# Reworked start-up of the first feed-forward block: warm-up matmuls, split weight loads, and an explicit per-step order for weight conversion, modulation and matmuls

A Trainium2 kernel in Tile, reviewed for correctness before it was run.

## The reference

~~~python
import math
import jax, jax.numpy as jnp
from jax import lax
import numpy as np
D_MODEL = 1024
BATCH = 1
SEQ = 256
DEPTH = 2
D_FF = 2816
DN_ALPHA = (2.0 * DEPTH) ** 0.25
DN_BETA = (8.0 * DEPTH) ** -0.25
LN_EPS = 1e-5
N_MOD = 9
RG_WIDTH = D_MODEL
RG_BLOCKS = 16
RG_BLOCK = RG_WIDTH // RG_BLOCKS
CONV_W = 4
RG_C = 8.0
GLA_HEADS = 4
GLA_DK = (D_MODEL // 2) // GLA_HEADS
GLA_DV = D_MODEL // GLA_HEADS
GLA_RANK = 16
GLA_TAU = 16.0
GLA_CHUNK = 64
EVEN_SPLITS = (RG_WIDTH, RG_WIDTH, GLA_HEADS * GLA_DK, GLA_HEADS * GLA_DK,
               GLA_HEADS * GLA_DV, GLA_HEADS * GLA_DV, GLA_RANK)
EVEN_OFFSETS = tuple(int(o) for o in np.cumsum(EVEN_SPLITS)[:-1])
EVEN_IN = sum(EVEN_SPLITS)
EVEN_MIX = RG_WIDTH + GLA_HEADS * GLA_DV
MLA_HEADS = 8
MLA_NOPE = 128
MLA_ROPE = 64
MLA_V = 128
MLA_Q_RANK = 256
MLA_KV_RANK = 128
MLA_QBLOCK = 128
ROPE_THETA = 10000.0
ODD_IN = MLA_Q_RANK + MLA_KV_RANK + MLA_ROPE
N_EVEN = (DEPTH + 1) // 2
N_ODD = DEPTH // 2
kernel_name = "hybrid_rglru_gla_mla_macaron_deepnorm_adaln"
F32 = jnp.float32
def layer_norm(x, g, b):
    xf = x.astype(F32)
    mu = jnp.mean(xf, -1, keepdims=True)
    var = jnp.mean(jnp.square(xf - mu), -1, keepdims=True)
    return ((xf - mu) * lax.rsqrt(var + LN_EPS) * g + b).astype(x.dtype)
def rms_norm(x, g):
    xf = x.astype(F32)
    return (xf * lax.rsqrt(jnp.mean(xf * xf, -1, keepdims=True) + LN_EPS) * g).astype(x.dtype)
def modulate(x, shift, scale):
    return x * (1 + scale[:, None, :]) + shift[:, None, :]
def deepnorm_residual(x, f, gate, g, b, weight=1.0):
    return layer_norm(DN_ALPHA * x + weight * (1 + gate[:, None, :]) * f, g, b)
def swiglu(u, w_in, w_out):
    gate, up = jnp.split(u @ w_in, 2, axis=-1)
    return (jax.nn.silu(gate) * up) @ w_out
def causal_depthwise_conv(x, w, b):
    C = x.shape[-1]
    y = lax.conv_general_dilated(x, w[:, None, :], window_strides=(1,),
                                 padding=[(CONV_W - 1, 0)],
                                 dimension_numbers=('NWC', 'WIO', 'NWC'),
                                 feature_group_count=C)
    return y + b
def rg_lru(x, w_a, b_a, w_x, b_x, lam):
    B_, S, C = x.shape
    xb = x.reshape(B_, S, RG_BLOCKS, RG_BLOCK)
    r = jax.nn.sigmoid(jnp.einsum('bsni,nij->bsnj', xb, w_a).reshape(B_, S, C) + b_a)
    i = jax.nn.sigmoid(jnp.einsum('bsni,nij->bsnj', xb, w_x).reshape(B_, S, C) + b_x)
    log_a = -RG_C * r.astype(F32) * jax.nn.softplus(-lam.astype(F32))
    a = jnp.exp(log_a)
    u = jnp.sqrt(-jnp.expm1(2.0 * log_a)) * (i * x).astype(F32)
    def combine(left, right):
        a1, b1 = left
        a2, b2 = right
        return a1 * a2, a2 * b1 + b2
    _, h = lax.associative_scan(combine, (a, u), axis=1)
    return h.astype(x.dtype)
def gla_chunked(q, k, v, log_alpha):
    B_, S, H, DK = q.shape
    DV = v.shape[-1]
    C = GLA_CHUNK
    N = S // C
    def chunk(t):
        return t.astype(F32).reshape(B_, N, C, H, t.shape[-1]).transpose(0, 1, 3, 2, 4)
    qc, kc, vc = chunk(q), chunk(k), chunk(v)
    bc = jnp.cumsum(chunk(log_alpha), axis=3)
    b_last = bc[..., -1:, :]
    q_dec = qc * jnp.exp(bc)
    k_inv = kc * jnp.exp(-bc)
    k_end = kc * jnp.exp(b_last - bc)
    mask = jnp.tril(jnp.ones((C, C), dtype=bool))
    scores = jnp.where(mask, jnp.einsum('bnhid,bnhjd->bnhij', q_dec, k_inv), 0.0)
    o_intra = jnp.einsum('bnhij,bnhjv->bnhiv', scores, vc)
    def step(state, inp):
        q_n, k_n, v_n, dec_n = inp
        o = jnp.einsum('bhcd,bhdv->bhcv', q_n, state)
        state = dec_n[..., None] * state + jnp.einsum('bhcd,bhcv->bhdv', k_n, v_n)
        return state, o
    s0 = jnp.zeros((B_, H, DK, DV), F32)
    xs = (q_dec.swapaxes(0, 1), k_end.swapaxes(0, 1), vc.swapaxes(0, 1),
          jnp.exp(b_last[..., 0, :]).swapaxes(0, 1))
    _, o_inter = lax.scan(step, s0, xs)
    o = o_intra + o_inter.swapaxes(0, 1)
    return o.transpose(0, 1, 3, 2, 4).reshape(B_, S, H, DV)
def even_mixer(u, w_in, conv_w, conv_b, rg_wa, rg_ba, rg_wx, rg_bx, rg_lam,
               gla_wa2, gla_ba, gla_norm_g, w_out):
    B_, S, _ = u.shape
    xa, ga, q, k, v, g, za = jnp.split(u @ w_in, EVEN_OFFSETS, axis=-1)
    xa = causal_depthwise_conv(xa, conv_w, conv_b)
    ya = rg_lru(xa, rg_wa, rg_ba, rg_wx, rg_bx, rg_lam) * jax.nn.gelu(ga)
    log_alpha = jax.nn.log_sigmoid((za @ gla_wa2 + gla_ba).astype(F32)) / GLA_TAU
    o = gla_chunked(q.reshape(B_, S, GLA_HEADS, GLA_DK) * (GLA_DK ** -0.5),
                    k.reshape(B_, S, GLA_HEADS, GLA_DK),
                    v.reshape(B_, S, GLA_HEADS, GLA_DV),
                    log_alpha.reshape(B_, S, GLA_HEADS, GLA_DK))
    yb = rms_norm(o, gla_norm_g).reshape(B_, S, GLA_HEADS * GLA_DV).astype(u.dtype) * jax.nn.silu(g)
    return jnp.concatenate([ya, yb], axis=-1) @ w_out
def rope_tables(positions):
    half = MLA_ROPE // 2
    freqs = ROPE_THETA ** (-jnp.arange(half, dtype=F32) / half)
    ang = positions.astype(F32)[..., None] * freqs
    return jnp.cos(ang)[:, :, None, :], jnp.sin(ang)[:, :, None, :]
def apply_rope(x, cos, sin):
    half = MLA_ROPE // 2
    x1, x2 = x[..., :half].astype(F32), x[..., half:].astype(F32)
    return jnp.concatenate([x1 * cos - x2 * sin, x2 * cos + x1 * sin], -1).astype(x.dtype)
def causal_block_attention(q, k, v):
    B_, S, H, Dqk = q.shape
    scale = Dqk ** -0.5
    nblk = S // MLA_QBLOCK
    qb = q.reshape(B_, nblk, MLA_QBLOCK, H, Dqk).swapaxes(0, 1)
    key_idx = jnp.arange(S)
    def one_block(args):
        q_blk, blk = args
        s = jnp.einsum('bqhd,bkhd->bhqk', q_blk, k).astype(F32) * scale
        q_idx = blk * MLA_QBLOCK + jnp.arange(MLA_QBLOCK)
        s = jnp.where(key_idx[None, :] <= q_idx[:, None], s, -jnp.inf)
        p = jax.nn.softmax(s, axis=-1).astype(v.dtype)
        return jnp.einsum('bhqk,bkhd->bqhd', p, v)
    o = lax.map(one_block, (qb, jnp.arange(nblk)))
    return o.swapaxes(0, 1).reshape(B_, S, H, v.shape[-1])
def odd_mixer(u, positions, w_in, q_norm_g, w_q_up, kv_norm_g, w_kv_up, w_out):
    B_, S, _ = u.shape
    cq, ckv, k_pe = jnp.split(u @ w_in, [MLA_Q_RANK, MLA_Q_RANK + MLA_KV_RANK], axis=-1)
    q = (rms_norm(cq, q_norm_g) @ w_q_up).reshape(B_, S, MLA_HEADS, MLA_NOPE + MLA_ROPE)
    kv = (rms_norm(ckv, kv_norm_g) @ w_kv_up).reshape(B_, S, MLA_HEADS, MLA_NOPE + MLA_V)
    q_nope, q_pe = q[..., :MLA_NOPE], q[..., MLA_NOPE:]
    k_nope, v = kv[..., :MLA_NOPE], kv[..., MLA_NOPE:]
    cos, sin = rope_tables(positions)
    q_pe = apply_rope(q_pe, cos, sin)
    k_pe = apply_rope(k_pe[:, :, None, :], cos, sin)
    q = jnp.concatenate([q_nope, q_pe], -1)
    k = jnp.concatenate([k_nope, jnp.broadcast_to(k_pe, (B_, S, MLA_HEADS, MLA_ROPE))], -1)
    o = causal_block_attention(q, k, v)
    return o.reshape(B_, S, MLA_HEADS * MLA_V) @ w_out
def setup_inputs(seed: int = 0) -> dict:
    key = jax.random.key(seed)
    ks = iter(jax.random.split(key, 40))
    nrm = lambda shape, s: jax.random.normal(next(ks), shape, F32) * s
    x = jax.random.normal(next(ks), (BATCH, SEQ, D_MODEL), F32)
    c = jax.random.normal(next(ks), (BATCH, D_MODEL), F32)
    offs = jax.random.randint(next(ks), (BATCH, 1), 0, 1024, dtype=jnp.int32)
    positions = jnp.arange(SEQ, dtype=jnp.int32)[None, :] + offs
    mod_w = nrm((DEPTH, D_MODEL, N_MOD * D_MODEL), 0.1 * D_MODEL ** -0.5)
    mod_b = nrm((DEPTH, N_MOD * D_MODEL), 0.01)
    ffn_in = nrm((DEPTH, 2, D_MODEL, 2 * D_FF), D_MODEL ** -0.5)
    ffn_out = nrm((DEPTH, 2, D_FF, D_MODEL), DN_BETA * D_FF ** -0.5)
    ln_g = 1.0 + nrm((DEPTH, 3, D_MODEL), 0.02)
    ln_b = nrm((DEPTH, 3, D_MODEL), 0.02)
    even_w_in = nrm((N_EVEN, D_MODEL, EVEN_IN), D_MODEL ** -0.5)
    conv_w = nrm((N_EVEN, CONV_W, RG_WIDTH), CONV_W ** -0.5)
    conv_b = nrm((N_EVEN, RG_WIDTH), 0.01)
    rg_wa = nrm((N_EVEN, RG_BLOCKS, RG_BLOCK, RG_BLOCK), RG_BLOCK ** -0.5)
    rg_ba = nrm((N_EVEN, RG_WIDTH), 0.01)
    rg_wx = nrm((N_EVEN, RG_BLOCKS, RG_BLOCK, RG_BLOCK), RG_BLOCK ** -0.5)
    rg_bx = nrm((N_EVEN, RG_WIDTH), 0.01)
    a_c = jax.random.uniform(next(ks), (N_EVEN, RG_WIDTH), F32, 0.9, 0.999)
    a0 = a_c ** (1.0 / RG_C)
    rg_lam = jnp.log(a0) - jnp.log1p(-a0)
    gla_wa2 = nrm((N_EVEN, GLA_RANK, GLA_HEADS * GLA_DK), GLA_RANK ** -0.5)
    gla_ba = nrm((N_EVEN, GLA_HEADS * GLA_DK), 0.1)
    gla_norm_g = 1.0 + nrm((N_EVEN, GLA_DV), 0.02)
    even_w_out = nrm((N_EVEN, EVEN_MIX, D_MODEL), DN_BETA * EVEN_MIX ** -0.5)
    odd_w_in = nrm((N_ODD, D_MODEL, ODD_IN), D_MODEL ** -0.5)
    q_norm_g = 1.0 + nrm((N_ODD, MLA_Q_RANK), 0.02)
    w_q_up = nrm((N_ODD, MLA_Q_RANK, MLA_HEADS * (MLA_NOPE + MLA_ROPE)), MLA_Q_RANK ** -0.5)
    kv_norm_g = 1.0 + nrm((N_ODD, MLA_KV_RANK), 0.02)
    w_kv_up = nrm((N_ODD, MLA_KV_RANK, MLA_HEADS * (MLA_NOPE + MLA_V)), MLA_KV_RANK ** -0.5)
    odd_w_out = nrm((N_ODD, MLA_HEADS * MLA_V, D_MODEL), DN_BETA * (MLA_HEADS * MLA_V) ** -0.5)
    return {"x": x, "c": c, "positions": positions, "mod_w": mod_w, "mod_b": mod_b,
            "ffn_in": ffn_in, "ffn_out": ffn_out, "ln_g": ln_g, "ln_b": ln_b,
            "even_w_in": even_w_in, "conv_w": conv_w, "conv_b": conv_b,
            "rg_wa": rg_wa, "rg_ba": rg_ba, "rg_wx": rg_wx, "rg_bx": rg_bx, "rg_lam": rg_lam,
            "gla_wa2": gla_wa2, "gla_ba": gla_ba, "gla_norm_g": gla_norm_g,
            "even_w_out": even_w_out, "odd_w_in": odd_w_in, "q_norm_g": q_norm_g,
            "w_q_up": w_q_up, "kv_norm_g": kv_norm_g, "w_kv_up": w_kv_up,
            "odd_w_out": odd_w_out}
def reference(x, c, positions, mod_w, mod_b, ffn_in, ffn_out, ln_g, ln_b,
              even_w_in, conv_w, conv_b, rg_wa, rg_ba, rg_wx, rg_bx, rg_lam,
              gla_wa2, gla_ba, gla_norm_g, even_w_out, odd_w_in, q_norm_g,
              w_q_up, kv_norm_g, w_kv_up, odd_w_out):
    c_act = jax.nn.silu(c)
    for l in range(DEPTH):
        mod = c_act @ mod_w[l] + mod_b[l]
        sh1, sc1, g1, sh2, sc2, g2, sh3, sc3, g3 = jnp.split(mod, N_MOD, axis=-1)
        f = swiglu(modulate(x, sh1, sc1), ffn_in[l, 0], ffn_out[l, 0])
        x = deepnorm_residual(x, f, g1, ln_g[l, 0], ln_b[l, 0], 0.5)
        u = modulate(x, sh2, sc2)
        if l % 2 == 0:
            e = l // 2
            m = even_mixer(u, even_w_in[e], conv_w[e], conv_b[e], rg_wa[e], rg_ba[e],
                           rg_wx[e], rg_bx[e], rg_lam[e], gla_wa2[e], gla_ba[e],
                           gla_norm_g[e], even_w_out[e])
        else:
            o = l // 2
            m = odd_mixer(u, positions, odd_w_in[o], q_norm_g[o], w_q_up[o],
                          kv_norm_g[o], w_kv_up[o], odd_w_out[o])
        x = deepnorm_residual(x, m, g2, ln_g[l, 1], ln_b[l, 1])
        f = swiglu(modulate(x, sh3, sc3), ffn_in[l, 1], ffn_out[l, 1])
        x = deepnorm_residual(x, f, g3, ln_g[l, 2], ln_b[l, 2], 0.5)
    return x
_drawn_inputs = setup_inputs
def setup_inputs(seed=0):
    import zlib
    import numpy as np
    out = dict(_drawn_inputs(seed))
    spreads = {}
    factors = {'mod_b': 5.637,
     'conv_b': 8.0,
     'rg_ba': 46.861,
     'rg_bx': 22.554,
     'gla_wa2': 3.566,
     'gla_ba': 8.0,
     'gla_norm_g': 8.0,
     'q_norm_g': 8.0,
     'kv_norm_g': 8.0}
    for name, (base, spread) in spreads.items():
        noise = np.random.default_rng([zlib.crc32(name.encode()), seed]).standard_normal(out[name].shape)
        drawn = base * np.exp(spread * noise) if base else spread * noise
        out[name] = __import__('jax').numpy.asarray(drawn.astype(out[name].dtype))
    for name, factor in factors.items():
        out[name] = (out[name] * factor).astype(out[name].dtype)
    return out
~~~

## The kernel before

This version passed the check below.

Parts that the change does not touch are left out, as marked.

~~~python
import math
from contextlib import ExitStack
import numpy as np
import concourse.bass as bass
import concourse.tile as tile
from concourse import mybir
from concourse.masks import make_identity
from concourse._compat import with_exitstack
F32 = mybir.dt.float32
F32R = mybir.dt.float32r
BF16 = mybir.dt.bfloat16
I32 = mybir.dt.int32
I8 = mybir.dt.int8
AF = mybir.ActivationFunctionType
DVE, ACT, PE = mybir.EngineType.DVE, mybir.EngineType.Activation, mybir.EngineType.PE
ALU = mybir.AluOpType
MULT, ADD, SUB, MAX, MIN = ALU.mult, ALU.add, ALU.subtract, ALU.max, ALU.min
P = 128
DM = 1024
KD = DM // P
SEQ = 256
DEPTH = 2
DFF = 2816
NJ = DFF // P
ALPHA = (2.0 * DEPTH) ** 0.25
EPS = 1e-5
RG_C = 8.0
NMOD = 9
CONV_W = 4
RB = 4
GH, GDK, GDV, GRANK, GC = 4, 128, 256, 16, 64
MH, NOPE, ROPE, MV = 8, 128, 64, 128
QR, KVR = 256, 128
SLAB = 16
GRP = 8
KSPLIT = 4
GRPE = 4
EARLY = 1
SH, SC, GT = 0, 1, 2
PRE, PREU = 4, 1
UOFF = 100
GOFF = 150
LPOOL = 5
LVEC = (5, 7)
LOUT = (1, 3, 5, 6, 7)
GLATE = 30
PAUSE = False
EOFF = 60
RAWSLABS = 1
NWARM = 12
FROW = 272
PADS = (128, 64, 416, 352)
def early(l, s):
    if s != 1:
        return [] if (l, s) == (0, 0) else [(("ffn_in", l, s // 2), half * NJ + j) for j in range(EARLY) for half in range(2)]
    if l % 2 == 0:
        return [(("even_in",), f) for f in range(2)]
    return [(("odd_in",), f) for f in ("ckv", "cq0", "cq1", "kp")]
def early_plan(l, s):
    for m, f in early(l, s):
        for k in range(KD):
            yield m, k, f
def ffn_passes(l, i):
    if early(l, 2 * i):
        return [(range(EARLY, EARLY + GRPE), range(KD))]
    a, b = range(GRP), range(GRP, 2 * GRP)
    return [(a, range(KSPLIT)), (b, range(KD)), (a, range(KSPLIT, KD))]
def ffn_plan(l, i):
    m = ("ffn_in", l, i)
    passes = ffn_passes(l, i)
    for g, ks in passes:
        for k in ks:
            for j in g:
                for half in range(2):
                    yield m, k, half * NJ + j
    for j in range(max(g.stop for g, _ in passes), NJ):
        for half in range(2):
            for k in range(KD):
                yield m, k, half * NJ + j
    for f in range(KD):
        for k in range(NJ):
            yield ("ffn_out", l, i), k, f
EVEN_STEPS = "dvRkqOASPga"
EVEN_FIRST = ["za", 20] + list(range(2, 8))
def even_plan():
# ... lines 86 to 89 left out
    for step in EVEN_STEPS:
        if step == "v":
            for half in range(2):
                for k in range(KD):
                    for c in range(4):
                        yield m, k, 24 + 4 * half + c
        for f in {"k": range(21, 24), "q": range(16, 20), "g": range(32, 40), "a": range(8, 16)}.get(step, ()):
            for k in range(KD):
# ... lines 98 to 105 left out
Q_ORDER = [("pe", 0), ("n", 0), ("n", 1), ("pe", 1), ("n", 2), ("n", 3), ("pe", 2), ("n", 4), ("n", 5),
           ("pe", 3), ("n", 6), ("n", 7)]
def odd_plan():
# ... lines 109 to 112 left out
    for kind, i in Q_ORDER:
        for key in [("n", i)] if kind == "n" else [("pe", i), ("pesw", i)]:
            for k in range(2):
                yield ("q_up",), k, key
# ... lines 117 to 119 left out
def full_plan():
    out = []
    for l in range(DEPTH):
        for s in range(3):
            SUBS.append([len(out)])
            out += list(early_plan(l, s))
            out += list(ffn_plan(l, s // 2) if s != 1 else even_plan() if l % 2 == 0 else odd_plan())
            SUBS[-1].append(len(out))
    return out
SUBS = []
PLAN = full_plan()
NSLAB = (len(PLAN) + SLAB - 1) // SLAB
COLS = {}
def _col(name, n):
    COLS[name] = (sum(c for _, c in COLS.values()), n)
_col("mod_b", DEPTH * NMOD * KD)
_col("ln_g", DEPTH * 3 * KD)
_col("ln_b", DEPTH * 3 * KD)
# ... lines 138 to 148 left out
NCOL = sum(c for _, c in COLS.values())
MOD_NEED = [[(0, 0), (0, 1)], [(0, 2), (0, 3), (0, 4)], [(0, 5), (0, 6), (0, 7)],
            [(0, 8), (1, 0), (1, 1)], [(1, 2), (1, 3), (1, 4)], [(1, 5), (1, 6), (1, 7)],
            [(1, 8)]]
def mod_plan():
    out = []
    for vecs in MOD_NEED:
        if len(vecs) == 2:
            out += [(l, v, j) for j in range(KD) for l, v in vecs]
        else:
            out += [(l, v, j) for l, v in vecs for j in range(KD)]
    return out
MODS = mod_plan()
NMODSLAB = len(MODS) // 2
def mod_targets():
    first = FIRST_MODS
    out, done = list(first), first[-1]
    for (a, b), n, skip in zip(SUBS, SHARE, SKIP):
        a, b = max(a // SLAB + skip, len(first)), b // SLAB - ENDGAP
        while len(out) < a:
            out.append(done)
        out += [done + int(math.ceil(n * (i + 1 - a) / (b - a))) for i in range(a, b)]
        done += n
    out += [NMODSLAB] * (NSLAB - len(out))
    return out
FIRST_MODS = (1, 2, 3, 4, 4, 4, 5, 5, 6, 7, 8, 8)
SHARE = (13, 11, 18, 18, 0, 4)
SKIP = (12, 14, 6, 6, 3, 8)
ENDGAP = 1
MOD_TARGETS = mod_targets()
@with_exitstack
def trunk_kernel(ctx: ExitStack, tc: tile.TileContext, xT, cvec, pos, wst, modw, colsd,
# ... lines 181 to 183 left out
    const = ctx.enter_context(tc.tile_pool(name="const", bufs=1))
    wraw = ctx.enter_context(tc.tile_pool(name="wraw", bufs=6))
    whi = ctx.enter_context(tc.tile_pool(name="whi", bufs=5))
    pads = [ctx.enter_context(tc.tile_pool(name="pad0", bufs=1))]
    wlo = ctx.enter_context(tc.tile_pool(name="wlo", bufs=5))
    pads.append(ctx.enter_context(tc.tile_pool(name="pad1", bufs=1)))
    main = ctx.enter_context(tc.tile_pool(name="main", bufs=1))
    wk = ctx.enter_context(tc.tile_pool(name="wk", bufs=2))
    pads.append(ctx.enter_context(tc.tile_pool(name="pad2", bufs=1)))
    ps_mm = ctx.enter_context(tc.tile_pool(name="ps_mm", bufs=6, space=bass.MemoryType.PSUM))
    ps_ax = ctx.enter_context(tc.tile_pool(name="ps_ax", bufs=2, space=bass.MemoryType.PSUM))
# ... lines 195 to 198 left out
    def T(pl, shape, dt=F32, tag=None, **kw):
        return pl.tile(shape, dt, tag=tag, name=nm(tag), **kw)
    def skip(pl, n, i):
        if n:
            pool.memset(T(pl, [P, n // 4], tag=f"skip{i}"), 0.0)
    for i, n in enumerate(PADS[:3]):
        skip(pads[i], n, i)
    def mmps():
        return T(ps_mm, [P, 512], tag="mm")
    def axps():
        return T(ps_ax, [P, 512], tag="ax")
    crow = T(main, [1, DM], tag="flat0")
    sync.dma_start(crow, cvec)
    cact = T(const, [P, DM], tag="cact")
    cols = T(const, [P, NCOL], tag="cols")
    def col(name, i, n=1):
        o = COLS[name][0]
        return cols[:, o + i:o + i + n]
    def constant(value, shape, tag):
        t = T(const, shape, tag=tag)
        pool.memset(t, value)
        return t
    ones_dm = constant(1.0 / DM, [P, P], "ones_dm")
    ones_p = constant(1.0 / P, [P, P], "ones_p")
    one_row = constant(1.0, [1, P], "one_row")
    ones_r = T(const, [P, P], F32R, tag="ones_r")
    act.activation(ones_r, ones_p, AF.Copy)
    eps_c = constant(EPS, [P, 1], "eps_c")
    one_c = constant(1.0, [P, 1], "one_c")
    ident = T(const, [P, P], tag="ident")
    make_identity(nc, ident)
    class Stream:
        RAW = 4
        HS = SLAB // 2
        AHEAD = 4
        def __init__(self):
            self.pos = 0
            self.raw = {}
            self.conv = {}
            self.ndma = 0
            self.nconv = 0
            self.nmod = 0
            self.todo = []
            self.behind = None
            self.pause = False
            self.modcols = {}
        def dma_to(self, n):
            while self.ndma < min(n, NSLAB):
                s = self.ndma
                self.mods_to(self.mod_target(s))
                t = T(wraw, [P, SLAB * P], tag="wraw")
                for h in range(1 if s else 2):
                    W2 = Stream.HS * P
                    sl = slice(0, 2 * W2) if s else slice(h * W2, (h + 1) * W2)
                    self.last_dma = sync.dma_start(t[:, sl], wst[s, :, sl])
                self.raw[s] = t
                self.ndma += 1
        def conv_to(self, n):
            self.dma_to((n - 1) // 2 + Stream.RAW)
            W2 = Stream.HS * P
            while self.nconv < min(n, 2 * NSLAB):
                s = self.nconv
                if s < 2 * RAWSLABS:
                    self.conv[s] = (self.raw[s // 2][:, (s % 2) * W2:(s % 2 + 1) * W2], None)
                    if s % 2:
                        self.raw.pop(s // 2)
                    self.nconv += 1
                    continue
                hi = T(whi, [P, W2], F32R, tag="whi")
                lo = T(wlo, [P, W2], F32R, tag="wlo")
                raw = self.raw[s // 2][:, (s % 2) * W2:(s % 2 + 1) * W2]
                act.activation(hi, raw, AF.Copy)
                i = vec.tensor_tensor(lo, raw, hi.bitcast(F32), SUB)
                if self.behind is not None:
                    queue_behind(i, self.behind)
                self.conv[s] = (hi, lo)
                if s % 2:
                    self.raw.pop(s // 2)
                self.nconv += 1
                if self.todo and not self.pause and self.todo[0][2] <= s // 2:
                    self.reduce()
                    if len(self.todo) > 4 and self.todo[0][2] <= s // 2:
                        self.reduce()
        def next(self, *keys):
            n = len(keys)
            assert tuple(PLAN[self.pos:self.pos + n]) == keys, (PLAN[self.pos], keys)
            s, o = divmod(self.pos, Stream.HS)
            assert o + n <= Stream.HS
            if o == 0:
                self.conv_to(s + 1 + Stream.AHEAD)
                self.conv.pop(s - 1, None)
            self.pos += n
            hi, lo = self.conv[s]
            sl = slice(o * P, (o + n) * P)
            return hi[:, sl], None if lo is None else lo[:, sl]
        def mod_target(self, s):
            return MOD_TARGETS[s]
        def mods_to(self, n):
            while self.nmod < n:
                t = T(wraw, [P, 2, DM], tag="wraw")
                if self.nmod:
                    sync.dma_start(t, modw[self.nmod])
                else:
                    sync.dma_start(t[:, 0, :], modw[0, :, 0])
                    sync.dma_start(cols, colsd)
                    sync.dma_start(t[:, 1, :], modw[0, :, 1])
                if self.nmod < KD:
                    sync.dma_start(x0[:, self.nmod, :], xT[:, self.nmod, :])
                self.todo += [(2 * self.nmod + q, t[:, q, :], self.ndma) for q in range(2)]
                self.nmod += 1
        def reduce(self):
            i, t, _ = self.todo.pop(0)
            l, v, j = MODS[i]
            if (l, v) not in self.modcols:
                self.modcols[(l, v)] = T(const, [P, KD], tag=f"mod{l}_{v}")
            junk = T(wk, [P, DM], BF16, tag="junk", bufs=1)
            i = vec.tensor_tensor_reduce(junk, t, cact, 1.0, col("mod_b", (l * NMOD + v) * KD + j),
                                         MULT, ADD, self.modcols[(l, v)][:, j:j + 1])
            if self.behind is not None:
                queue_behind(i, self.behind)
        def mod(self, l, v):
            last = max(i for i, q in enumerate(MODS) if q[:2] == (l, v))
            self.mods_to(1 + last // 2)
            while self.todo and self.todo[0][0] <= last:
                self.reduce()
            return self.modcols[(l, v)]
    x0 = T(main, [P, KD, SEQ], tag="yy")
    W = Stream()
    def mm3(ps, wt, mv, start, stop, shared=False):
        hi, lo = wt
        if lo is None:
            pe.matmul(ps, hi, mv, start=start, stop=stop, skip_group_check=shared)
            return
        mh, ml = mv
        pe.matmul(ps, hi, mh, start=start, stop=False, skip_group_check=shared)
        pe.matmul(ps, hi, ml, start=False, stop=False, skip_group_check=shared)
        pe.matmul(ps, lo, mh, start=False, stop=stop, skip_group_check=shared)
    def queue_behind(i, j):
        tc.add_manual_dep(i.ins, j.ins.name, mybir.DependencyInfo(
            mybir.DependencyClass.NoSync, mybir.DependencyReason.DATA), reason="order")
    class Tables:
        def __init__(self):
            self.users = []
            self.load = None
        def use(self, name):
            self.load = act.preload_act_table_set(name)
            for i in self.users:
                queue_behind(self.load, i)
            self.users = [self.load]
        def __call__(self, out, in_, func, **kw):
            i = act.activation(out, in_, func, **kw)
            queue_behind(i, self.load)
            self.users.append(i)
            return i
    ta = Tables()
    ta.use("silu_and_others")
    for i in range(2):
        ps = mmps()
        pe.matmul(ps, one_row, crow[:, i * 512:(i + 1) * 512], start=True, stop=True)
        ta(cact[:, i * 512:(i + 1) * 512], ps, AF.Silu)
    ps = mmps()
    for i in range(NWARM):
        pe.matmul(ps[:, :P], ident, ones_dm, start=True, stop=True)
    def split(src, hi, lo):
        act.activation(hi, src, AF.Copy)
        return vec.tensor_tensor(lo, src, hi.bitcast(F32), SUB)
    uhi = T(main, [P, KD, SEQ], F32R, tag="uhi")
    ulo = T(main, [P, KD, SEQ], F32R, tag="ulo")
    ax = T(main, [P, KD, SEQ], tag="ax")
    def flat(q, dt=F32):
        return T(main, [P, KD * FROW], dt, tag=f"flat{q}")
    def u(k):
        return uhi[:, k, :], ulo[:, k, :]
    cosT = T(const, [P, SEQ], tag="cosT")
    sinT = T(const, [P, SEQ], tag="sinT")
    def rope_tables():
        pi = T(wk, [P, SEQ], I32, tag="shift", bufs=1)
        sync.dma_start(pi, pos.broadcast_to([P, SEQ]))
        r = T(wk, [P, SEQ], tag="v", bufs=1)
        n = T(wk, [P, SEQ], tag="t", bufs=1)
        vec.tensor_copy(r, pi)
        vec.tensor_scalar(r, r, col("freq", 0), None, MULT)
        magic = 1.5 * 2.0 ** 23
        for e in (12, 0):
            two_pi = 2.0 * math.pi * 2.0 ** e
            parts, rest = [], two_pi
            for _ in range(4):
                b = 2.0 ** (math.floor(math.log2(rest)) - 7)
                parts.append(math.floor(rest / b) * b)
                rest -= parts[-1]
            parts.append(float(np.float32(rest)))
            vec.tensor_scalar(n, r, 1.0 / two_pi, magic, MULT, ADD)
            vec.tensor_scalar(n, n, magic, None, SUB)
            for p in parts:
                vec.scalar_tensor_tensor(r, n, -p, r, MULT, ADD)
        vec.tensor_scalar(r, r, math.pi, -math.pi, MIN, MAX)
        hp = T(const, [P, 1], tag="hp")
        vec.memset(hp, math.pi / 2)
        act.activation(n, r, AF.Abs)
        ta(sinT, r, AF.Sin, scale=col("sign", 0))
        ta(cosT, n, AF.Sin, scale=-1.0, bias=hp)
    scp0 = T(const, [P, KD], tag="scp0")
    W.dma_to(1)
    first_done = set()
    def first_u(k):
        if k in first_done:
            return
        first_done.add(k)
        W.mods_to(k + 1)
        while W.todo and W.todo[0][0] < 2 * k + 2:
            W.reduce()
        kk = slice(k, k + 1)
        sc0, sh0 = W.modcols[(0, SC)], W.modcols[(0, SH)]
        vec.tensor_scalar(scp0[:, kk], sc0[:, kk], 1.0, None, ADD)
        ut = T(wk, [P, SEQ], tag="ut")
        act.activation(ut, x0[:, k, :], AF.Identity, bias=sh0[:, kk], scale=scp0[:, kk])
        if k < RAWSLABS:
            u_raw[k] = ut
        else:
            vec.tensor_scalar(uhi[:, k, :], x0[:, k, :], scp0[:, kk], sh0[:, kk], MULT, ADD)
            u_last[0] = vec.tensor_tensor(ulo[:, k, :], ut, uhi[:, k, :].bitcast(F32), SUB)
            first_ax(k)
    u_raw = {}
    u_last = [None]
    def first_ax(k):
        act.mul(ax[:, k, :], x0[:, k, :], ALPHA)
    class Boundary:
        def __init__(self, l, s, weight):
            ta.use("abs_reciprocal_sqrt_and_small")
            self.next_table = "silu_and_others" if s != 0 else \
                "natural_log_exp_and_others" if l % 2 == 0 else "abs_reciprocal_sqrt_and_small"
            self.l, self.s, self.weight = l, s, weight
            self.values = None
            self.done = set()
            g = W.mod(l, 3 * s + GT)
            self.gate = T(wk, [P, KD], tag="gate")
            vec.tensor_scalar(self.gate, g, 1.0, weight, ADD, MULT)
            self.y = T(main, [P, KD, SEQ], tag="yy")
            self.acc = T(wk, [P, 2, SEQ], tag="acc", bufs=1)
            o = (l * 3 + s) * KD
            self.g, self.b = col("ln_g", o, KD), col("ln_b", o, KD)
            self.last = l == DEPTH - 1 and s == 2
            if not self.last:
                nl, ns = (l, s + 1) if s < 2 else (l + 1, 0)
                sc, sh = W.mod(nl, 3 * ns + SC), W.mod(nl, 3 * ns + SH)
                self.A = T(wk, [P, KD], tag="A")
                self.B = T(wk, [P, KD], tag="B")
# ... lines 446 to 453 left out
                vec.tensor_scalar(self.hA, self.A, -0.5, None, MULT)
                self.next = (nl, ns)
                self.ya = [flat(q, F32R)[:, :KD * (SEQ + 2)].rearrange("p (k c) -> p k c", k=KD) for q in range(2)]
                hi, lo = self.ya
                for c, a in ((SEQ, self.A), (SEQ + 1, self.B)):
                    act.activation(hi[:, :, c], a, AF.Copy)
                    vec.tensor_tensor(lo[:, :, c], a, hi[:, :, c].bitcast(F32), SUB)
        def scaled(self, f):
            if not self.last:
                hi, lo = (t[:, f, :SEQ] for t in self.ya)
                y, a = self.y[:, f, :], self.A[:, f:f + 1]
                act.activation(hi, y, AF.Identity, scale=a)
                vec.scalar_tensor_tensor(lo, y, a, hi.bitcast(F32), MULT, SUB)
        def shift_out(self):
            y = self.y[:, 0, :]
            yr = T(wk, [P, SEQ], F32R, tag="shift", bufs=1)
            with tc.high_priority():
                act.activation(yr, y, AF.Copy)
            sp = axps()
            pe.matmul(sp[:, :SEQ], ones_r, yr, start=True, stop=True)
            shift = T(wk, [P, SEQ], tag="shift", bufs=1)
            with tc.high_priority():
                act.activation(shift, sp[:, :SEQ], AF.Copy)
                for a, b in ((1, 2), (2, 5), (5, KD)):
                    vec.tensor_tensor(ax[:, a:b, :], ax[:, a:b, :],
                                      shift.rearrange("p (o s) -> p o s", o=1).broadcast_to([P, b - a, SEQ]), SUB)
                    if a == 1:
                        vec.tensor_tensor(y, y, shift, SUB)
                        ysq = T(wk, [P, SEQ], tag="ysq")
                        act.activation(ysq, y, AF.Square)
                self.scaled(0)
            self.p0 = (y, ysq)
        def tile_out(self, f, ps):
            y = self.y[:, f, :]
            with tc.high_priority():
# ... lines 489 to 493 left out
                if f < KD - 1:
                    p = self.p0 if f == 1 else (self.acc[:, 0, :], self.acc[:, 1, :])
                    vec.tensor_tensor(self.acc[:, 0, :], p[0], y, ADD)
                    vec.tensor_tensor(self.acc[:, 1, :], p[1], ysq, ADD)
# ... lines 498 to 500 left out
        def stats(self, y, ysq):
            mp, qp = axps(), axps()
            mean, e2 = mp[:, :SEQ], qp[:, :SEQ]
            pe.matmul(mean, ones_dm, self.acc[:, 0, :], start=True, stop=False)
            pe.matmul(e2, ones_dm, self.acc[:, 1, :], start=True, stop=False)
            pe.matmul(mean, ones_dm, y, start=False, stop=True)
            pe.matmul(e2, ones_dm, ysq, start=False, stop=True)
            def center(k):
                vec.tensor_tensor(self.y[:, k, :], self.y[:, k, :], mean, SUB)
            odd_next = not self.last and self.next[1] == 1 and self.next[0] % 2
            with tc.high_priority(), tc.manual_schedule(engines={DVE, ACT}):
                v = T(wk, [P, SEQ], tag="v", bufs=1)
                act.activation(v, mean, AF.Square)
                msb = T(wk, [P, SEQ], tag="mean", bufs=1)
                act.activation(msb, mean, AF.Copy)
                if self.last:
                    for k in range(LPOOL, KD):
                        pool.tensor_tensor(self.y[:, k, :], self.y[:, k, :], msb, SUB)
                vec.tensor_tensor(v, e2, v, SUB)
                for k in range(PRE):
                    center(k)
# ... lines 522 to 530 left out
                W.behind = rlast
                W.pause = PAUSE
            self.center = center
            if not odd_next:
                for k in range(PREU):
                    self.u(k)
            self.values = []
            for m, f in early(*self.next):
                ps = mmps()
                for k in range(KD):
                    mm3(ps[:, :SEQ + 2], W.next((m, k, f)), [t[:, k, :] for t in self.ya], k == 0, k == KD - 1)
                with tc.high_priority(offset=EOFF):
                    wab = T(wk, [P, 2], tag="wab", bufs=4)
                    act.activation(wab, ps[:, SEQ:SEQ + 2], AF.Copy)
                    t = T(wk, [P, SEQ], tag="early", bufs=4)
                    vec.scalar_tensor_tensor(t, msb, wab[:, 0:1], ps[:, :SEQ], MULT, SUB)
                    vec.scalar_tensor_tensor(t, t, 0.5, r, MULT, MULT)
                self.values.append((t, wab[:, 1:2]))
            if odd_next:
                for k in range(PRE, KD):
                    center(k)
        def u(self, k):
            if k < PREU and k in self.done:
                return
            self.done.add(k)
            with tc.high_priority(offset=UOFF):
                if k >= PRE:
                    self.center(k)
                xa = T(wk, [P, SEQ], tag="ut")
                vec.scalar_tensor_tensor(xa, self.y[:, k, :], self.hA[:, k:k + 1], self.r, MULT, MULT)
                act.activation(uhi[:, k, :], xa, AF.Identity, bias=self.B[:, k:k + 1])
                vec.scalar_tensor_tensor(ulo[:, k, :], xa, self.B[:, k:k + 1], uhi[:, k, :].bitcast(F32), ADD, SUB)
        def residual(self, ks=range(KD)):
            W.pause = False
            for k in ks:
                xg = T(wk, [P, SEQ], tag="xh", bufs=3)
                vec.scalar_tensor_tensor(xg, self.y[:, k, :], self.ag[:, k:k + 1], self.r, MULT, MULT)
                act.activation(ax[:, k, :], xg, AF.Identity, bias=self.ab[:, k:k + 1])
        def normal(self, k, r):
            kk = slice(k, k + 1)
            xh = T(wk, [P, SEQ], tag="xh", bufs=3)
            vec.scalar_tensor_tensor(xh, self.y[:, k, :], -0.5, r, MULT, MULT)
            if k in LVEC:
                vec.tensor_scalar(self.y[:, k, :], xh, self.g[:, kk], self.b[:, kk], MULT, ADD)
            else:
                act.activation(self.y[:, k, :], xh, AF.Identity, bias=self.b[:, kk], scale=self.g[:, kk])
            if k in LOUT:
                n = k - max([-1] + [q for q in LOUT if q < k])
                sync.dma_start(outT[:, k + 1 - n:k + 1, :], self.y[:, k + 1 - n:k + 1, :])
    def rsqrt2(v, n, pl=wk):
        r = T(pl, [P, n], tag="r", bufs=1)
        t = T(pl, [P, n], tag="t", bufs=1)
        ta(r, v, AF.Abs_reciprocal_sqrt, bias=eps_c)
        ta(t, r, AF.Square)
        vec.scalar_tensor_tensor(t, v, EPS, t, ADD, MULT)
        last = vec.scalar_tensor_tensor(r, t, 3.0, r, SUB, MULT)
        return r, last
    def ffn(l, i, prev):
        with tc.tile_pool(name=nm("ffn"), bufs=1) as fp:
            hhi = T(fp, [P, NJ, SEQ], F32R, tag="hhi")
            hlo = T(fp, [P, NJ, SEQ], F32R, tag="hlo")
            m = ("ffn_in", l, i)
            def glu(j, pg, pu, bg=0.0, bu=0.0, off=100):
                with tc.high_priority(offset=off):
                    sg = T(wk, [P, SEQ], tag="sg")
                    ta(sg, pg, AF.Silu, bias=bg)
                    h = T(wk, [P, SEQ], tag="h")
                    vec.scalar_tensor_tensor(h, pu, bu, sg, ADD, MULT)
                    split(h, hhi[:, j, :], hlo[:, j, :])
            for j in range(EARLY if prev else 0):
                (pg, bg), (pu, bu) = prev.values[2 * j:2 * j + 2]
                glu(j, pg, pu, bg, bu)
            passes = ffn_passes(l, i)
            part = {}
            for g, ks in passes:
                grp = {j: mmps() if q < 6 else axps() for q, j in enumerate(g)}
                for k in ks:
                    prev.u(k) if prev else first_u(k)
                    if not prev and k < RAWSLABS and part == {}:
                        W.conv_to(2 * RAWSLABS + 1)
                        first_u(k + 1)
                    for j in g:
                        for half in range(2):
                            wt = W.next((m, k, half * NJ + j))
                            mm3(grp[j][:, half * SEQ:(half + 1) * SEQ], wt, u_raw[k] if wt[1] is None else u(k),
                                k == ks[0] and half == 0, k == ks[-1], True)
                    if not prev and k in u_raw:
                        queue_behind(split(u_raw.pop(k), uhi[:, k, :], ulo[:, k, :]), u_last[0])
                        first_ax(k)
                if ks[-1] < KD - 1:
                    keep = [flat(q) for q in range(2)]
                for q, j in enumerate(g):
                    ps = grp[j]
                    if ks[-1] < KD - 1:
                        part[j] = keep[q // 4][:, (q % 4) * 512:(q % 4 + 1) * 512]
                        act.activation(part[j], ps, AF.Copy)
                        continue
                    off = GOFF
                    if j in part:
                        off -= GLATE * q
                        with tc.high_priority(offset=off):
                            vec.tensor_tensor(part[j], ps, part[j], ADD)
                        ps = part[j]
                    glu(j, ps[:, :SEQ], ps[:, SEQ:], off=off)
            if prev:
                prev.residual()
            for j in range(max(g.stop for g, _ in passes), NJ):
                pp = [mmps(), mmps()]
                for half in range(2):
                    for k in range(KD):
                        mm3(pp[half][:, :SEQ], W.next((m, k, half * NJ + j)), u(k),
                            k == 0, k == KD - 1)
                glu(j, pp[0][:, :SEQ], pp[1][:, :SEQ])
            if l == 0 and i == 0:
                rg_decay()
            if l == 1 and i == 0:
                rope_tables()
            bd = Boundary(l, 0 if i == 0 else 2, 0.5)
            for f in range(KD):
                ps = mmps()
                for k in range(NJ):
                    mm3(ps[:, :SEQ], W.next((("ffn_out", l, i), k, f)), (hhi[:, k, :], hlo[:, k, :]),
                        k == 0, k == NJ - 1)
                    if f == 1 and k == NJ // 2:
                        bd.shift_out()
                bd.tile_out(f, ps[:, :SEQ])
        return bd
    q4 = T(const, [P, KD], tag="q4")
    mh2 = T(const, [P, KD], tag="mh2")
    hba = T(const, [P, KD], tag="hba")
    hbx = T(const, [P, KD], tag="hbx")
    def rg_decay():
        sp8 = T(wk, [P, KD], tag="rg_sp8", bufs=1)
        e = T(wk, [P, KD], tag="rg_e", bufs=1)
        z = T(wk, [P, KD], tag="rg_z", bufs=1)
        lam = col("rg_lam", 0, KD)
        act.activation(e, lam, AF.Abs)
        ta.use("exp_and_others")
        ta(e, e, AF.Exp, scale=-1.0)
        ta.use("silu_and_others")
        vec.tensor_scalar(z, e, 2.0, None, ADD)
# ... lines 672 to 682 left out
        vec.tensor_scalar(mh2, sp8, -0.5, None, MULT)
        vec.tensor_scalar(hba, col("rg_ba", 0, KD), 0.5, None, MULT)
        vec.tensor_scalar(hbx, col("rg_bx", 0, KD), 0.5, None, MULT)
    def even(l, prev):
        with tc.tile_pool(name=nm("even"), bufs=1) as ep, tc.tile_pool(name=nm("ew"), bufs=2) as ew:
# ... lines 688 to 690 left out
            rgall = T(wraw, [P, KD, 2, P], tag="wraw")
            queue_behind(sync.dma_start(rgall, rgw), W.last_dma)
            wa2t = T(ep, [GRANK, GH * GDK], tag="wa2t")
            sync.dma_start(wa2t, wa2)
# ... lines 695 to 704 left out
            def full(f):
                ps = mmps()
                for k in range(KD):
                    mm3(ps[:, :SEQ], W.next((m, k, f)), u(k), k == 0, k == KD - 1)
                return ps[:, :SEQ]
            for j, (t, b) in enumerate(prev.values):
                act.activation(xa[:, j, hw:], t, AF.Identity, bias=b)
            def rglru(j0):
                rg1 = T(ep, [P, 2, RB, SEQ], tag="ya1")
                rg2 = T(ep, [P, 2, RB, SEQ], tag="ya2")
                xc, tz, pz, ww = rg1[:, 0], rg1[:, 1], rg2[:, 0], rg2[:, 1]
                for q in range(RB):
                    j = j0 + q
                    kk = slice(j, j + 1)
                    x = xc[:, q, :]
                    rgt = rgall[:, j]
                    act.activation(x, xa[:, j, hw:], AF.Identity, bias=col("conv_b", j),
                                   scale=col("conv_w", hw * KD + j))
                    for t in range(hw):
                        vec.scalar_tensor_tensor(x, xa[:, j, t:t + SEQ], col("conv_w", t * KD + j), x, MULT, ADD)
                    gp = axps()
                    pe.matmul(gp[:, :SEQ], rgt[:, 0, :], x, start=True, stop=True)
                    pe.matmul(gp[:, SEQ:], rgt[:, 1, :], x, start=True, stop=True)
                    thr = T(wk, [P, SEQ], tag="sg")
                    thi = T(wk, [P, SEQ], tag="xh", bufs=3)
                    ta(thr, gp[:, :SEQ], AF.Tanh, bias=hba[:, kk], scale=0.5)
                    ta(thi, gp[:, SEQ:], AF.Tanh, bias=hbx[:, kk], scale=0.5)
                    ta(tz[:, q, :], thr, AF.Tanh, bias=q4[:, kk], scale=q4[:, kk])
                    ta(pz[:, q, :], thr, AF.Exp, bias=mh2[:, kk], scale=mh2[:, kk])
                    vec.scalar_tensor_tensor(x, thi, 1.0, x, ADD, MULT)
                vec.tensor_scalar(pz, pz, 0.5, 0.5, MULT, ADD)
                vec.scalar_tensor_tensor(ww, tz, 1.0, pz, ADD, MULT)
                vec.scalar_tensor_tensor(pz, ww, 2.0, pz, SUB, MULT)
                vec.tensor_scalar(ww, pz, -2.0, -1.0, MULT, ADD)
                ta.use("sqrt_and_others")
# ... lines 740 to 742 left out
                for q in range(RB):
                    vec.tensor_tensor_scan(xa[:, j0 + q, :SEQ], ww[:, q, :], tz[:, q, :], 0.0, MULT, ADD)
            za = T(wk, [GRANK, SEQ], tag="shift", bufs=1)
            grp = [mmps() for _ in range(4)]
            first = {f: grp[q // 2][:, (q % 2) * SEQ:(q % 2 + 1) * SEQ] for q, f in enumerate(EVEN_FIRST)}
            for k in range(KD):
                prev.u(k)
                for q, f in enumerate(EVEN_FIRST):
                    mm3(first[f], W.next((m, k, f)), u(k), k == 0 and q % 2 == 0, k == KD - 1, True)
# ... lines 752 to 918 left out
    def odd(l, prev):
        with tc.tile_pool(name=nm("odd"), bufs=1) as op_, tc.tile_pool(name=nm("ow"), bufs=2) as ow:
# ... lines 921 to 1063 left out
def _lay_out(inp):
# ... lines 1065 to 1109 left out
    freq = np.tile((10000.0 ** (-np.arange(half, dtype=np.float64) / half)).astype(np.float32), P // half)
    sign = np.tile(np.concatenate([-np.ones(half), np.ones(half)]).astype(np.float32), P // ROPE)
# ... lines 1112 to 1130 left out
def kernel(**inputs):
# ... lines 1132 to 1136 left out
    args = [nc.dram_tensor(n, a.shape, mybir.dt.from_np(a.dtype), kind="ExternalInput").ap()
            for n, a in arrays.items()]
    args.append(nc.dram_tensor("outT", (P, KD, SEQ), F32, kind="ExternalOutput").ap())
# ... lines 1140 to 1145 left out
~~~

## The change

The change shortens the start of the kernel, up to the end of the first matmul pass. Warm-up matmuls run before and after the conditioning row's broadcast. The first slabs load in halves, and the `1 +` of the first scale vector is folded into its bias column. For each of the first `KSPLIT` steps, ordering edges fix the sequence of weight conversions, modulation reductions and input splits on ScalarE and VectorE. The matmuls of each half slab are issued term by term, so that those needing the low-order parts come later.

~~~diff
--- before.py
+++ after.py
@@ -46,9 +46,9 @@
 GLATE = 30
 PAUSE = False
 EOFF = 60
 RAWSLABS = 1
-NWARM = 12
+NWARM = (3, 8)
 FROW = 272
 PADS = (128, 64, 416, 352)
 def early(l, s):
     if s != 1:
@@ -217,9 +217,10 @@
     def constant(value, shape, tag):
         t = T(const, shape, tag=tag)
         pool.memset(t, value)
         return t
-    ones_dm = constant(1.0 / DM, [P, P], "ones_dm")
+    ones_dm = T(const, [P, P], tag="ones_dm")
+    vec.memset(ones_dm, 1.0 / DM)
     ones_p = constant(1.0 / P, [P, P], "ones_p")
     one_row = constant(1.0, [1, P], "one_row")
     ones_r = T(const, [P, P], F32R, tag="ones_r")
     act.activation(ones_r, ones_p, AF.Copy)
@@ -240,17 +241,19 @@
             self.nmod = 0
             self.todo = []
             self.behind = None
             self.pause = False
+            self.ahead = Stream.AHEAD
+            self.after = None
             self.modcols = {}
         def dma_to(self, n):
             while self.ndma < min(n, NSLAB):
                 s = self.ndma
                 self.mods_to(self.mod_target(s))
                 t = T(wraw, [P, SLAB * P], tag="wraw")
-                for h in range(1 if s else 2):
+                for h in range(2 if s <= KSPLIT else 1):
                     W2 = Stream.HS * P
-                    sl = slice(0, 2 * W2) if s else slice(h * W2, (h + 1) * W2)
+                    sl = slice(h * W2, (h + 1) * W2) if s <= KSPLIT else slice(0, 2 * W2)
                     self.last_dma = sync.dma_start(t[:, sl], wst[s, :, sl])
                 self.raw[s] = t
                 self.ndma += 1
         def conv_to(self, n):
@@ -266,10 +269,11 @@
                     continue
                 hi = T(whi, [P, W2], F32R, tag="whi")
                 lo = T(wlo, [P, W2], F32R, tag="wlo")
                 raw = self.raw[s // 2][:, (s % 2) * W2:(s % 2 + 1) * W2]
-                act.activation(hi, raw, AF.Copy)
+                ia = act.activation(hi, raw, AF.Copy)
                 i = vec.tensor_tensor(lo, raw, hi.bitcast(F32), SUB)
+                self.last_conv = ia, i
                 if self.behind is not None:
                     queue_behind(i, self.behind)
                 self.conv[s] = (hi, lo)
                 if s % 2:
@@ -284,9 +288,9 @@
             assert tuple(PLAN[self.pos:self.pos + n]) == keys, (PLAN[self.pos], keys)
             s, o = divmod(self.pos, Stream.HS)
             assert o + n <= Stream.HS
             if o == 0:
-                self.conv_to(s + 1 + Stream.AHEAD)
+                self.conv_to(s + 1 + self.ahead)
                 self.conv.pop(s - 1, None)
             self.pos += n
             hi, lo = self.conv[s]
             sl = slice(o * P, (o + n) * P)
@@ -311,10 +315,14 @@
             l, v, j = MODS[i]
             if (l, v) not in self.modcols:
                 self.modcols[(l, v)] = T(const, [P, KD], tag=f"mod{l}_{v}")
             junk = T(wk, [P, DM], BF16, tag="junk", bufs=1)
-            i = vec.tensor_tensor_reduce(junk, t, cact, 1.0, col("mod_b", (l * NMOD + v) * KD + j),
-                                         MULT, ADD, self.modcols[(l, v)][:, j:j + 1])
+            bias = scb[:, j:j + 1] if (l, v) == (0, SC) else col("mod_b", (l * NMOD + v) * KD + j)
+            i = vec.tensor_tensor_reduce(junk, t, cact, 1.0, bias, MULT, ADD, self.modcols[(l, v)][:, j:j + 1])
+            self.last_reduce = i
+            if self.after is not None:
+                queue_behind(i, self.after)
+                self.after = None
             if self.behind is not None:
                 queue_behind(i, self.behind)
         def mod(self, l, v):
             last = max(i for i, q in enumerate(MODS) if q[:2] == (l, v))
@@ -322,8 +330,9 @@
             while self.todo and self.todo[0][0] <= last:
                 self.reduce()
             return self.modcols[(l, v)]
     x0 = T(main, [P, KD, SEQ], tag="yy")
+    scb = T(const, [P, KD], tag="scb")
     W = Stream()
     def mm3(ps, wt, mv, start, stop, shared=False):
         hi, lo = wt
         if lo is None:
@@ -351,15 +360,19 @@
             self.users.append(i)
             return i
     ta = Tables()
     ta.use("silu_and_others")
+    def warm(n):
+        ps = mmps()
+        for _ in range(n):
+            i = pe.matmul(ps[:, :P], ones_dm, ones_dm, start=True, stop=True)
+        return i
+    warm(NWARM[0])
     for i in range(2):
         ps = mmps()
         pe.matmul(ps, one_row, crow[:, i * 512:(i + 1) * 512], start=True, stop=True)
         ta(cact[:, i * 512:(i + 1) * 512], ps, AF.Silu)
-    ps = mmps()
-    for i in range(NWARM):
-        pe.matmul(ps[:, :P], ident, ones_dm, start=True, stop=True)
+    warm(NWARM[1])
     def split(src, hi, lo):
         act.activation(hi, src, AF.Copy)
         return vec.tensor_tensor(lo, src, hi.bitcast(F32), SUB)
     uhi = T(main, [P, KD, SEQ], F32R, tag="uhi")
@@ -396,10 +409,11 @@
         vec.memset(hp, math.pi / 2)
         act.activation(n, r, AF.Abs)
         ta(sinT, r, AF.Sin, scale=col("sign", 0))
         ta(cosT, n, AF.Sin, scale=-1.0, bias=hp)
-    scp0 = T(const, [P, KD], tag="scp0")
     W.dma_to(1)
+    vec.tensor_scalar(scb, col("mod_b", SC * KD, KD), 1.0, None, ADD)
+    W.pause = True
     first_done = set()
     def first_u(k):
         if k in first_done:
             return
@@ -407,20 +421,35 @@
         W.mods_to(k + 1)
         while W.todo and W.todo[0][0] < 2 * k + 2:
             W.reduce()
         kk = slice(k, k + 1)
-        sc0, sh0 = W.modcols[(0, SC)], W.modcols[(0, SH)]
-        vec.tensor_scalar(scp0[:, kk], sc0[:, kk], 1.0, None, ADD)
+        scp0, sh0 = W.modcols[(0, SC)], W.modcols[(0, SH)]
+        stepwise = k < KSPLIT
+        on_act, on_vec = [], [W.last_reduce]
+        if stepwise:
+            W.conv_to(2 * k + 3)
+            on_act.append(W.last_conv[0])
+            on_vec.append(W.last_conv[1])
+        if k >= RAWSLABS:
+            on_act.append(act.activation(uhi[:, k, :], x0[:, k, :], AF.Identity, bias=sh0[:, kk], scale=scp0[:, kk]))
         ut = T(wk, [P, SEQ], tag="ut")
-        act.activation(ut, x0[:, k, :], AF.Identity, bias=sh0[:, kk], scale=scp0[:, kk])
+        on_act.append(act.activation(ut, x0[:, k, :], AF.Identity, bias=sh0[:, kk], scale=scp0[:, kk]))
         if k < RAWSLABS:
             u_raw[k] = ut
-        else:
-            vec.tensor_scalar(uhi[:, k, :], x0[:, k, :], scp0[:, kk], sh0[:, kk], MULT, ADD)
-            u_last[0] = vec.tensor_tensor(ulo[:, k, :], ut, uhi[:, k, :].bitcast(F32), SUB)
-            first_ax(k)
+            on_act.append(act.activation(uhi[:, k, :], ut, AF.Copy))
+        on_vec.append(vec.tensor_tensor(ulo[:, k, :], ut, uhi[:, k, :].bitcast(F32), SUB))
+        if stepwise:
+            W.conv_to(2 * k + 4)
+            on_act.append(W.last_conv[0])
+            on_vec.append(W.last_conv[1])
+            if k == 0:
+                on_act.append(on_act.pop(0))
+            for chain in (on_act, on_vec):
+                for i, j in zip(chain[1:], chain):
+                    queue_behind(i, j)
+            W.after = on_vec[-1]
+        first_ax(k)
     u_raw = {}
-    u_last = [None]
     def first_ax(k):
         act.mul(ax[:, k, :], x0[:, k, :], ALPHA)
     class Boundary:
         def __init__(self, l, s, weight):
@@ -605,19 +634,27 @@
             for g, ks in passes:
                 grp = {j: mmps() if q < 6 else axps() for q, j in enumerate(g)}
                 for k in ks:
                     prev.u(k) if prev else first_u(k)
-                    if not prev and k < RAWSLABS and part == {}:
-                        W.conv_to(2 * RAWSLABS + 1)
-                        first_u(k + 1)
+                    if not prev and part == {}:
+                        W.ahead = 2
+                        for j0 in range(0, len(g), Stream.HS // 2):
+                            some = [(j, half) for j in g[j0:j0 + Stream.HS // 2] for half in range(2)]
+                            wts = [W.next((m, k, half * NJ + j)) for j, half in some]
+                            mh, ml = (u_raw[k], None) if k in u_raw else u(k)
+                            terms = [(0, mh)] if k in u_raw else [(0, mh), (1, mh), (0, ml)]
+                            for t, (w, mv) in enumerate(terms):
+                                for (j, half), wt in zip(some, wts):
+                                    pe.matmul(grp[j][:, half * SEQ:(half + 1) * SEQ], wt[w], mv,
+                                              start=k == ks[0] and half == 0 and t == 0,
+                                              stop=k == ks[-1] and t == len(terms) - 1, skip_group_check=True)
+                        W.ahead = Stream.AHEAD
+                        continue
                     for j in g:
                         for half in range(2):
-                            wt = W.next((m, k, half * NJ + j))
-                            mm3(grp[j][:, half * SEQ:(half + 1) * SEQ], wt, u_raw[k] if wt[1] is None else u(k),
+                            mm3(grp[j][:, half * SEQ:(half + 1) * SEQ], W.next((m, k, half * NJ + j)), u(k),
                                 k == ks[0] and half == 0, k == ks[-1], True)
-                    if not prev and k in u_raw:
-                        queue_behind(split(u_raw.pop(k), uhi[:, k, :], ulo[:, k, :]), u_last[0])
-                        first_ax(k)
+                W.pause = False
                 if ks[-1] < KD - 1:
                     keep = [flat(q) for q in range(2)]
                 for q, j in enumerate(g):
                     ps = grp[j]
~~~

## The check

The check is the build for the chip, then a run in the instruction-level simulator with its race detector on. The run must end, and the outputs must be finite and agree with the reference within bounds. The ways it can end:

A. it passes
B. a data race: two accesses to the same memory (SBUF, PSUM or DRAM) that nothing orders, a PSUM bank conflict among them
C. a semaphore race: a wait that different increments can meet, or an increment or clear that is not ordered with a wait and can change what the wait sees
D. deadlock or hang: instructions wait on each other for ever, whether the build finds the cycle, the simulator stops, or the run times out
E. NaN or inf turns up in an output or on the way
F. wrong values: finite, but they differ from the reference by more than the check allows
G. a read of memory that was never written or still holds another tile's data, or an access out of bounds
H. the build refuses the kernel: no space, an operand or instruction that the hardware rules do not allow, or a check of the builder such as low-precision accumulation
I. the chip stops the program with an error

## The review, before the run

**Plan and stream.** Each half slab has `HS = 8` blocks. `some` holds 4 values of `j` times 2 halves, so it takes exactly one half slab in the order of `ffn_plan`. `early(0, 0)` is empty, so the position starts aligned. With `W.ahead = 2`, `next` asks for at most what `first_u(k)` has already converted through `conv_to(2 * k + 4)`. Safe.

**PSUM.** Each group owns one bank. `start` is set only for `k == ks[0] and half == 0 and t == 0`; half 1 then finds its bits clear and overwrites. Later terms accumulate in both column ranges. The warm-up tiles have no reader and are released after their matmuls. Safe.

**Folded scale.** `scb` is written after `W.dma_to(1)` has issued the `cols` load and before any `reduce`. Index `SC * KD + j` matches `(l * NMOD + v) * KD + j` for (0, SC). Only `first_u` uses that vector, because the scale vectors of `Boundary` start at (0, 4). `scb` replaces `scp0` at equal size.

**Split inputs.** For `k = 0`, `uhi` is a rounded copy of `ut`. For later `k`, both come from the same ScalarE expression. `ulo` is their difference, and pass 2 finds all three terms ready. `u_raw[0]` is no longer popped, but the raw path is closed once `part` is filled.

**Slots of `wraw`.** The order is mod0, s0, mod1, s1, mod2, s2, mod3, s3, s4, and so on over 6 slots. mod3 can take mod0's slot after reductions 0 and 1. s3 and s4 can follow s1, s0 or mod1, and none of those releases needs a later load. `W.pause` delays reductions, but `first_u` performs the two that each step needs.

**Slots of `whi` for k = 1 to 3.** The chain is c(2k+2), `uhi`, `ut`, c(2k+3), where cN is the `hi` conversion of half slab N. c7 needs half slab 2 released, c8 needs 3 and c9 needs 4. Those matmuls belong to earlier steps. No cycle.

**Step k = 0, the least trusted place.** `W.conv_to(2 * k + 3)` skips raw halves 0 and 1 and traces c2. Then come `ut`, the `uhi` copy and, from `W.conv_to(2 * k + 4)`, c3. The list is `[c2, ut, uhi, c3]`.

`on_act.append(on_act.pop(0))` runs after c3 has been appended, so the list becomes `[ut, uhi, c3, c2]`. The loop `queue_behind(i, j)` then places c2 behind c3, an edge to an instruction traced later. Every other new edge points to earlier work.

c2 and c3 are the first writes of two successive tiles with tag `whi`. Tiles of one tag get their slots in the order in which the code first writes them. c3's tile must therefore wait until c2 has written its own, while the manual edge makes c2 wait for c3. Five free slots do not help, since the conflict is over order.

Everything downstream is caught too. `lo2` reads c2's output, and `on_vec` puts `ulo0` and `lo3` behind it. `W.after` puts the next reduction behind `lo3`. The scheduler should therefore find no ready instruction and report a deadlock at build. Moving c2 before c3 was appended would have given `[ut, uhi, c2, c3]`, which has no such conflict.

If the allocator did not insist on tag order here, the data dependencies alone are acyclic: `lo2` would just start later. In that case the kernel should pass. That is the main doubt.

**Races and numerics.** Dependencies remain Tile's own, and the new edges are same-engine ordering. The arithmetic changes only by rounding.

Chances: A 0.36, B 0.02, C 0.01, D 0.52, E 0.01, F 0.03, G 0.01, H 0.03, I 0.01.

Forecast: D

## The result

The version deadlocked.

~~~text
DeadlockException: Deadlock detected!
Tile ag_1043_6493 (needed by I-6495, InstTensorScalarPtr from kernel.py::480) is waiting for a slot of tag 'ag' of pool 'wk' (bufs=2); all of that tag's slots are held by ag_314_1823, ag_689_4227.
Tile ab_1044_6494 (needed by I-6496, InstTensorScalarPtr from kernel.py::481) is waiting for a slot of tag 'ab' of pool 'wk' (bufs=2); all of that tag's slots are held by ab_315_1824, ab_690_4228.
Tile wraw_52_192 (needed by I-193, InstDMACopy from kernel.py::256) is waiting for a slot of tag 'wraw' of pool 'wraw' (bufs=6); all of that tag's slots are held by wraw_46_174, wraw_47_177, wraw_48_180, wraw_49_183, wraw_50_186, wraw_51_189.
If the tiles on a line above must be live at the same time, raise bufs= for their tag or give some of them another tag.
  line 1177, in kernel: with _tile.TileContext(nc) as tc:
~~~

## The repair

A later version passed the same check. Against the failing version:

~~~diff
--- before.py
+++ after.py
@@ -419,36 +419,35 @@
             return
         first_done.add(k)
         W.mods_to(k + 1)
         while W.todo and W.todo[0][0] < 2 * k + 2:
             W.reduce()
         kk = slice(k, k + 1)
         scp0, sh0 = W.modcols[(0, SC)], W.modcols[(0, SH)]
         stepwise = k < KSPLIT
         on_act, on_vec = [], [W.last_reduce]
+        def next_half(n):
+            W.conv_to(n)
+            if k >= RAWSLABS:
+                on_act.append(W.last_conv[0])
+                on_vec.append(W.last_conv[1])
         if stepwise:
-            W.conv_to(2 * k + 3)
-            on_act.append(W.last_conv[0])
-            on_vec.append(W.last_conv[1])
+            next_half(2 * k + 1)
         if k >= RAWSLABS:
             on_act.append(act.activation(uhi[:, k, :], x0[:, k, :], AF.Identity, bias=sh0[:, kk], scale=scp0[:, kk]))
         ut = T(wk, [P, SEQ], tag="ut")
         on_act.append(act.activation(ut, x0[:, k, :], AF.Identity, bias=sh0[:, kk], scale=scp0[:, kk]))
         if k < RAWSLABS:
             u_raw[k] = ut
             on_act.append(act.activation(uhi[:, k, :], ut, AF.Copy))
         on_vec.append(vec.tensor_tensor(ulo[:, k, :], ut, uhi[:, k, :].bitcast(F32), SUB))
         if stepwise:
-            W.conv_to(2 * k + 4)
-            on_act.append(W.last_conv[0])
-            on_vec.append(W.last_conv[1])
-            if k == 0:
-                on_act.append(on_act.pop(0))
+            next_half(2 * k + 2)
             for chain in (on_act, on_vec):
                 for i, j in zip(chain[1:], chain):
                     queue_behind(i, j)
             W.after = on_vec[-1]
         first_ax(k)
     u_raw = {}
     def first_ax(k):
         act.mul(ax[:, k, :], x0[:, k, :], ALPHA)
     class Boundary:
@@ -630,19 +629,19 @@
                 (pg, bg), (pu, bu) = prev.values[2 * j:2 * j + 2]
                 glu(j, pg, pu, bg, bu)
             passes = ffn_passes(l, i)
             part = {}
             for g, ks in passes:
                 grp = {j: mmps() if q < 6 else axps() for q, j in enumerate(g)}
                 for k in ks:
                     prev.u(k) if prev else first_u(k)
                     if not prev and part == {}:
-                        W.ahead = 2
+                        W.ahead = 0
                         for j0 in range(0, len(g), Stream.HS // 2):
                             some = [(j, half) for j in g[j0:j0 + Stream.HS // 2] for half in range(2)]
                             wts = [W.next((m, k, half * NJ + j)) for j, half in some]
                             mh, ml = (u_raw[k], None) if k in u_raw else u(k)
                             terms = [(0, mh)] if k in u_raw else [(0, mh), (1, mh), (0, ml)]
                             for t, (w, mv) in enumerate(terms):
                                 for (j, half), wt in zip(some, wts):
                                     pe.matmul(grp[j][:, half * SEQ:(half + 1) * SEQ], wt[w], mv,
                                               start=k == ks[0] and half == 0 and t == 0,
~~~

## Which parts matter

Each of these was run through the same check:

- only the part of the repair at lines 428 to 431 (from `if stepwise:`) of the failing version: deadlocked, as before
- only the part of the repair at lines 639 to 639 (from `W.ahead = 2`) of the failing version: deadlocked, as before
- the repair without its part at lines 441 to 445 (from `W.conv_to(2 * k + 4)`) of the failing version: deadlocked, as before
- the repair without its part at lines 639 to 639 (from `W.ahead = 2`) of the failing version: deadlocked, as before

## Why

**The fault.** At k = 0, `first_u` builds its ScalarE order list in this sequence. `W.conv_to(2 * k + 3)` traces the conversion of half slab 2 (c2, the `act.activation(hi, raw, AF.Copy)`). Next come `ut` and the copy into `uhi`. Then `W.conv_to(2 * k + 4)` traces c3. The list is `[c2, ut, uhi, c3]`.

`on_act.append(on_act.pop(0))` runs after c3 has been appended and leaves `[ut, uhi, c3, c2]`. `queue_behind(i, j)` then makes c2 wait for c3.

In code order c2 comes first and c3 second. They are the first writes of two successive `whi` tiles, and tiles of one tag are first written in code order. So c3 waits for c2 over that order, and c2 waits for c3 over the manual edge. Free `whi` slots do not help.

**How the message comes about.** Line 256 is the slab load. The `dma_to(5)` inside `conv_to(3)` allocates, in code order, mod1, s1, mod2, s2, mod3, s3, s4. Each is one tile plus two DMAs, which is the spacing of three from `wraw_46_174` to `wraw_52_192`. So the holders are mod1 to s3, and the waiter, last in code order, is s4.

mod0 and s0 had already given up their slots, so reductions 0 and 1 and the raw matmuls of step 0 were scheduled. s4 needs s1 or mod1 back:

- s1 is read by c2, c3 and their `lo` subtractions.
- mod1 is read by the next two reductions, and `W.after` puts the first of those behind lo3. `on_vec` puts lo3 behind `ulo0`, and `ulo0` behind lo2, which needs c2.

Both stop at the pair c2 and c3. No `whi` line appears, which fits a wait over order and not over a full tag. The `ag` and `ab` lines name tiles of a later `Boundary` and look like consequences.

**The repair.** `next_half(2 * k + 1)` and `next_half(2 * k + 2)` move each conversion one step later. At k = 0 only raw halves are reached, and `if k >= RAWSLABS` appends nothing. The rotation is deleted, so the list is `[ut, uhi]`. At k = 1 it is `[c2, uhi, ut, c3]`. Every edge points to earlier work, and this version passed the check.

**The runs of parts.** Each partial version deadlocked, and by the code each still has a cycle:

- Only line 639: `first_u` has already converted all that `W.next` asks for, so the lists and the c2/c3 contradiction are unchanged.
- Only lines 428–431, or the repair without 441–445: at k = 0 the list is `[ut, uhi, c3]`, and the rotation gives `[uhi, c3, ut]`. `ut` waits for c3, c3 for `uhi`, and `uhi` reads `ut`.
- The repair without line 639: `W.next` with `ahead = 2` traces c2 and c3 during step 0. At k = 1 both `next_half` calls convert nothing and append the stale `W.last_conv`. The list `[c3, uhi, ut, c3]` closes on itself.

So `W.ahead = 0` does not touch the original contradiction. The later conversion schedule needs it.

**Not settled.** No run removes the rotation alone. Deleting the two lines `if k == 0:` and `on_act.append(on_act.pop(0))`, or rotating before c3 is appended, should be the smallest cure (not run). The message never names c2 or c3.

## On a chip

The build stops, so there is no program to run on a chip. The edge alone would ask only that c2 run after c3 on ScalarE, and the data dependencies allow that; what refuses it is the builder's rule on first writes of one tag. This rests on the code and that rule, since no chip run is shown.

## The review in hindsight

The review was right in letter and cause. The deciding step was to write out the list after the rotation, "so the list becomes `[ut, uhi, c3, c2]`", and to see that every other new edge points to earlier work. It then set that one edge against the order of first writes within tag `whi` and noted that "Five free slots do not help, since the conflict is over order."

It also had the release chain that the message shows: "s3 and s4 can follow s1, s0 or mod1", with the next reduction behind `lo3`. It did not join the two to say that the report would name `wraw`, with s4 waiting. Joining them would also have shown why the `whi` conflict surfaces under another tag.

Its chance of 0.36 for a pass hung on whether the allocator insists on tag order here. The result and the point where the schedule stopped support that it does, though no run isolates the edge. Its alternative `[ut, uhi, c2, c3]` remains not run.

## What to carry to other kernels

When manual ordering edges are built from a list, write the list out for every trip, the special first trip included, and check that each edge points to work traced earlier. An edge that reverses the first writes of two tiles of one tag can deadlock even when slots are free and the data has no cycle. If a helper reports the last instruction it issued, check that each call really issued one: the repair without its `ahead` change appended the same conversion twice and deadlocked as well. The tag in the message may lie downstream, so count back from the held tiles to the first instruction that could not run.
